# A change to a kernel

A Trainium2 kernel in raw Bass. Each change is traced through the code before it is run; then its result is given, and at the end why.

## The inputs

From the reference program:

~~~python
D_MODEL = 1024
BATCH = 1
SEQ = 512
DEPTH = 1
CHUNK = 64
Q_BLOCK = 128
NORM_EPS = 1e-6
MLA_HEADS = 8
MLA_Q_RANK = 384
MLA_KV_RANK = 256
MLA_NOPE = 64
MLA_ROPE = 32
MLA_QK_DIM = MLA_NOPE + MLA_ROPE
MLA_V = 64
ROPE_THETA = 10000.0
FOX_HEADS = 8
FOX_HEAD_DIM = 64
FOX_WIDTH = FOX_HEADS * FOX_HEAD_DIM
SSM_HEADS = 16
SSM_HEAD_DIM = 64
SSM_INNER = SSM_HEADS * SSM_HEAD_DIM
SSM_GROUPS = 2
SSM_STATE = 128
SSM_CONV = 4
SSM_XBC = SSM_INNER + 2 * SSM_GROUPS * SSM_STATE
D_FF = 2816
FFN_CONV = 3
N_BRANCH = 3
MLA_OUT = MLA_HEADS * MLA_V
MLA_IN = MLA_Q_RANK + MLA_KV_RANK + MLA_ROPE
FOX_IN = 3 * FOX_WIDTH + FOX_HEADS
SSM_IN = SSM_INNER + SSM_XBC + SSM_HEADS
GATE_IN = N_BRANCH * D_MODEL
D_IN = MLA_IN + FOX_IN + SSM_IN + GATE_IN
PLE_DIM = 256
BRANCH_WIDTH = D_MODEL // 2
N_BRANCH_2 = 4
SG_BLOCK = 128
SG_GROUPS = 4
SG_WIDTH = BRANCH_WIDTH
GLA_HEADS = 4
GLA_DK = 64
GLA_DV = BRANCH_WIDTH // GLA_HEADS
GLA_RANK = 16
GLA_TAU = 16.0
ATT_HEADS = 8
ATT_BAND = 9
def setup_inputs(seed=0):
    out = dict(first_inputs(seed))
    for name, value in second_inputs(seed + 1).items():
        if name != "x":
            out[name + "_2"] = value
    return out
def setup_inputs(seed=0):
    import zlib
    import numpy as np
    out = dict(_drawn_inputs(seed))
    spreads = {}
    factors = {'norm_mix_g': 3.041,
     'b_gate': 8.0,
     'mla_q_norm_g': 8.0,
     'mla_kv_norm_g': 8.0,
     'mla_q_gain': 8.0,
     'mla_k_gain': 8.0,
     'fox_q_gain': 8.0,
     'fox_k_gain': 8.0,
     'ssm_conv_b': 22.78,
     'ssm_D': 180.979,
     'ssm_norm_g': 20.242,
     'norm_ffn_g': 3.566,
     'ffn_conv_b': 7.219,
     'sg_ln_g_2': 42.073,
     'sg_ln_b_2': 172.765,
     'gla_b_a_2': 5.881,
     'gla_norm_g_2': 37.459,
     'conv_dw_b_2': 19.132,
     'conv_ln_g_2': 145.233,
     'conv_ln_b_2': 200.0,
     'b_gate_2': 29.6,
     'norm3_g_2': 200.0,
     'b_ple_gate_2': 200.0,
     'norm1_g_2': 2.783,
     'sg_b_2': 29.363,
     'gla_w_a2_2': 3.502,
     'att_rel_bias_2': 24.466,
     'norm2_g_2': 8.0,
     'p_2': 8.0,
     'w_ple_gate_2': 8.0,
     'w_ple_2': 8.0}
    for name, (base, spread) in spreads.items():
        noise = np.random.default_rng([zlib.crc32(name.encode()), seed]).standard_normal(out[name].shape)
        drawn = base * np.exp(spread * noise) if base else spread * noise
        out[name] = __import__('jax').numpy.asarray(drawn.astype(out[name].dtype))
    for name, factor in factors.items():
        out[name] = (out[name] * factor).astype(out[name].dtype)
    return out
~~~

## The kernel

This version passes the check below. Parts that the changes do not touch are left out, as marked.

~~~python
from contextlib import ExitStack
import numpy as np
import concourse.bass as bass
from concourse import mybir
F32 = mybir.dt.float32
F32R = mybir.dt.float32r
I32 = mybir.dt.int32
ALU = mybir.AluOpType
ACT = mybir.ActivationFunctionType
AX = mybir.AxisListType.X
P = 128
EPS = 1e-6
# ... lines 13 to 16 left out
def build(nc, A, out):
    S, DM = A["x"].shape[1:]
    NT = S // P
# ... lines 20 to 25 left out
    SH = A["ssm_D"].shape[1]
# ... lines 27 to 39 left out
        for cc in range(2):
# ... lines 41 to 45 left out
    SCAN_GATES = [[x] for x in order[2:11]]
# ... lines 47 to 50 left out
    with ExitStack() as ctx:
        def sb(name, shape, dt=F32):
            return ctx.enter_context(nc.sbuf_tensor(name, shape, dt))
        def sem(name):
            return ctx.enter_context(nc.semaphore(name))
# ... lines 56 to 74 left out
            arena_r = again.enter_context(nc.sbuf_tensor("arena_r", [P, AREA], F32R))
# ... lines 76 to 78 left out
        ident = sb("ident", [P, P])
        ones = sb("ones", [P, P])
        with ExitStack() as again:
            mask_r = again.enter_context(nc.sbuf_tensor("mask_r", [P, S], F32R))
# ... lines 83 to 97 left out
        drow = sb("drow", [P, SH])
        pick = sb("pick", [P, SH])
        unit = sb("unit", [P, 1], F32R)
        ps = [ctx.enter_context(nc.psum_tensor(f"ps{i}", [P, 512], F32)) for i in range(NB)]
        def split_at(off, *shape):
            return at(off, *shape, area=arena_r)
# ... lines 104 to 106 left out
        def split_rows(tag, n):
            if tag == "G1":
                if n < 2:
                    return split_beside(0, 4, S), split_beside(4 * S, 4, S)
                return split_at(16384, KT, S), split_at(20480, KT, S)
            return split_at(8192 + 2048 * (n % 2), 4, S), split_at(12288 + 2048 * (n % 2), 4, S)
        def whole_row(tag, n, k):
            if tag == "G1" and n == 2:
                return at(12288, NT, KT, P)[:, :, k, :]
            return at(2048 * n + k * S, S).rearrange("p (t i) -> p t i", t=NT)
        def gate_places(tag):
            if tag == "G1":
                return at(0, 1, 4, S), at(4096, KT, S), split_at(8192, KT, S), split_at(12288, KT, S)
            return at(20480, 2, 4, S), at(16384, KT, S), split_at(0, KT, S), split_at(4096, KT, S)
# ... lines 121 to 129 left out
        def plain(ap):
            return ap.bitcast(F32)
# ... lines 132 to 139 left out
        def bc(ap, shape):
            return ap.to_broadcast(shape)
# ... lines 142 to 176 left out
        diagonals_ready = sem("diagonals_ready")
# ... lines 178 to 196 left out
        act_ready = sem("act_ready")
        y_split = sem("y_split")
        sum_ready = sem("sum_ready")
        prod_ready = sem("prod_ready")
        merged_ready = sem("merged_ready")
        sgu_out = sem("sgu_out")
        conf_out = sem("conf_out")
        x_ready = sem("x_ready")
        h_ready = sem("h_ready")
        ssm_rows = sem("ssm_rows")
        ssm_exp = sem("ssm_exp")
        decay_ready = sem("decay_ready")
        mix_ready = sem("mix_ready")
        xdt_ready = sem("xdt_ready")
        yc_ready = sem("yc_ready")
        yn_ready = sem("yn_ready")
        rel_in = sem("rel_in")
        rel_tab = sem("rel_tab")
        rel_out = sem("rel_out")
        rel_tiles = sem("rel_tiles")
        load_in = sem("load_in")
        pool_zero = sem("pool_zero")
        gate_bias_ready = sem("gate_bias_ready")
        decay_sums_ready = sem("decay_sums_ready")
        decay_exps_ready = sem("decay_exps_ready")
        decayed_keys_ready = sem("decayed_keys_ready")
        gla_out_ready = sem("gla_out_ready")
        sgu_values_ready = sem("sgu_values_ready")
        sgu_weights_ready = sem("sgu_weights_ready")
        conv_centred = sem("conv_centred")
        conv_squared = sem("conv_squared")
        conv_added = sem("conv_added")
        conv_scaled = sem("conv_scaled")
        conv_root_ready = sem("conv_root_ready")
        xw_ready = sem("xw_ready")
        xd_ready = sem("xd_ready")
        ssm_rs = sem("ssm_rs")
        ple_gates_ready = sem("ple_gates_ready")
        rel_dram = nc.dram_tensor("rel_dram", [HEADS, 640], F32, kind="Internal").ap()
        col = {}
        place = []
        def param(name, ap, n):
            start = place[-1][1] + place[-1][2] if place else 0
            if start // P != (start + n - 1) // P:
# ... lines 241 to 299 left out
        slabs = []
        release = []
        stage_slabs = []
        XN, JUNK = 16384, 20480
        TAPS = A["conv_dw_w_2"].shape[1]
        FIRST_TAPS = 8
        TAP_ORDER = [(j, c) for cs in ((0, 1), (2, 3)) for j in range(FIRST_TAPS) for c in cs]
        TAP_ORDER += [(j, c) for j in range(FIRST_TAPS, TAPS) for c in range(4)]
        TAPS_SLAB, LAST_TAPS = 10, 10
        BIAS = 14336
        GLU, CONV = 23040, 6144
        first_params = [p for p in place if p[1] < P]
        slab_of = {}
        def use(eng, name):
            eng.wait_ge(pe_done, DONE[name])
            return ps[HOME[name][0]]
        def freed(ins, name):
            ins.then_inc(bank_free[HOME[name][0]], 1)
        def taken(eng, name):
# ... lines 319 to 324 stand in the diff
        @block.tensor
        def _(pe):
            parts = [0]
            def bank(name, counted=True, pinned=None, hold=False):
                if pinned is None:
                    pinned = ring.pop(0)
                    if not hold:
                        ring.append(pinned)
                HOME[name] = (pinned, uses[pinned])
                if counted:
                    DONE[name] = len(DONE) + 1
                slab_of[name] = len(slabs) - 1
                if uses[pinned]:
                    pe.wait_ge(bank_free[pinned], uses[pinned])
                uses[pinned] += 1
                return ps[pinned]
            ring, uses = list(range(NB)), [0] * NB
            def slab(kt, cols, *pieces):
                i = len(slabs)
# ... lines 344 to 353 left out
            def gemm_f(name, w, kt, c0, tiles, src, n0=0, between=None):
                for c in range(tiles):
                    b = bank((name, n0 + c))
                    for k in range(kt):
                        sl = slice(c0 + c * P, c0 + (c + 1) * P)
# ... lines 359 to 413 left out
            def gemm_f_by_halves(name, w, tiles, between=None):
                banks = [bank((name, c), counted=False) for c in range(tiles)]
                for half in range(2):
# ... lines 417 to 420 left out
                    cols = slice(half * S // 2, (half + 1) * S // 2)
# ... lines 422 to 429 left out
            def pair(off, tiles):
                return split_at(off, tiles, S), split_at(off + tiles * S, tiles, S)
# ... lines 432 to 436 left out
            def norm_half(half):
                tag, n, _ = norm_now
                pe.wait_ge(xn_ready, NT * n + 2 * half + 2)
                for i in range(KT // 2):
                    b = bank((tag, half, i))
                    for k in (2 * i, 2 * i + 1):
                        for t in range(2):
                            tr = pe.transpose(b[:, (k % 2) * 2 * P + t * P:(k % 2) * 2 * P + (t + 1) * P],
                                              at(XN, NT, DM)[:, 2 * half + t, k * P:(k + 1) * P], ident[:, :])
                    tr.then_inc(pe_done, 1)
            def attention(tags, first, lhs, rhs, v, p, pts, ready, beside_scores=None):
                ring[:] = [b for b in ring if b != PAIR_BANK]
                steps = len(tags) * STEPS
                def turns(step):
                    tag, j, pair, t = step_of(tags, step)
                    for r in (2 * j, 2 * j + 1):
# ... lines 453 to 455 left out
                        for kb in range(t + 1):
                            tr = pe.transpose(b[:, (c + kb) * P:(c + kb + 1) * P],
                                              weights(p, r)[:, kb * P:(kb + 1) * P], ident[:, :])
# ... lines 459 to 508 left out
            def turn_head(tag, which, h, src, d):
                b = bank((tag, which, h))
                for t in range(NT):
                    tr = pe.transpose(b[0:d, t * P:(t + 1) * P], src[:, t, h, 0:d], ident[:, :])
# ... lines 513 to 517 left out
            def pe_init():
                pe.wait_ge(consts, 1)
                pe.wait_ge(gain_in, 16)
                pe.transpose(bank("gain")[:, 0:KT], rows[0:KT, 0, :], ident[0:KT, 0:KT]).then_inc(pe_done, 1)
            def pe_mla():
                def first_parameters():
                    pe.wait_ge(first_params_in, 16 * (len(first_params) - 1))
                    pe.transpose(bank(("par", 0))[:, 0:P], rows[:, 0, :], ident[:, :]).then_inc(pe_done, 1)
                for i in range(2):
# ... lines 527 to 532 left out
                    if i == 0:
                        pe.wait_ge(params_in, 16 * (len(place) - len(first_params)))
                        for j in range(1, NPAR):
                            b = bank(("par", j))
                            pe.transpose(b[:, 0:P], rows[:, j, :], ident[:, :]).then_inc(pe_done, 1)
# ... lines 538 to 544 left out
                for t in range(NT):
                    tr = pe.transpose(b[:, t * ROPE:(t + 1) * ROPE], at(1024, S)[0:ROPE, t * P:(t + 1) * P],
                                      ident[0:ROPE, 0:ROPE])
# ... lines 548 to 551 left out
                for j, k in enumerate((0, 3)):
                    for t in range(NT):
                        mm = pe.matmul(b[:, 4 * j + t:4 * j + t + 1], sq[:, k, t * P:(t + 1) * P],
                                       ones[:, 0:1], start=True, stop=True)
# ... lines 556 to 574 left out
                for t in range(NT):
                    tr = pe.transpose(b[:, t * HEADS:(t + 1) * HEADS], Fc[0:HEADS, t * P:(t + 1) * P],
                                      ident[0:HEADS, 0:HEADS])
# ... lines 578 to 599 left out
            def pe_ssm():
                acc = at(21512, 3, S)
                full = A["w_in"][0].rearrange("(k p) n -> p k n", p=P)
                def turn_conv(c):
# ... lines 604 to 606 left out
                    for t in range(NT):
                        tr = pe.transpose(b[:, t * P:(t + 1) * P], src[:, t * P:(t + 1) * P], ident[:, :])
# ... lines 609 to 614 left out
                for t in range(NT):
                    tr = pe.transpose(b[:, t * P:(t + 1) * P], SS[:, t * P:(t + 1) * P], ident[:, :])
                tr.then_inc(pe_done, 1)
                b = bank("cdec")
                for t in range(NT):
                    mm = pe.matmul(b[:, t * SH:(t + 1) * SH], EB[0:SH, t, :], ident[0:SH, 0:SH],
# ... lines 621 to 630 left out
                for x in PRE_GATES:
                    gate_slab("G1", *x)
                BC, Bt = at(16384, 4, S), at(18432, NT, 256)
                xdt, xw, St, M = at(20480, DM), at(21504, DM), at(22528, DM), at(23552, 2, 4, P)
                pe.wait_ge(act_ready, 12)
                def yturn(t):
                    for half in range(2):
                        b = bank(("yT", t, half))
                        pe.wait_ge(yn_ready, t + 1)
                        for k in range(4):
                            tr = pe.transpose(b[:, k * P:(k + 1) * P],
                                              at(12288, NT, DM)[:, t, (4 * half + k) * P:(4 * half + k + 1) * P],
                                              ident[:, :])
                        tr.then_inc(pe_done, 1)
                for t in range(NT):
                    tok = slice(t * P, (t + 1) * P)
                    b = bank(("cb", t))
                    for g in range(2):
                        mm = pe.matmul(b[:, g * P:(g + 1) * P], BC[:, g, tok], BC[:, 2 + g, tok],
# ... lines 650 to 660 stand in the diff
                        for g in range(2):
                            b = bank(("yo", t, g))
                            pe.matmul(b[:, :], BC[:, 2 + g, tok], St[:, g * 512:(g + 1) * 512],
                                      start=True, stop=True).then_inc(pe_done, 1)
                    if t < NT - 1:
                        for g in range(2):
                            b = bank(("up", t, g))
                            if g == 0:
                                pe.wait_ge(xw_ready, t + 1)
                            pe.matmul(b[:, :], Bt[:, t, g * P:(g + 1) * P], xw[:, g * 512:(g + 1) * 512],
                                      start=True, stop=True).then_inc(pe_done, 1)
                    arow(0)
                    for n, kind, cc, j in SCAN_GATES[2 * t]:
                        gate_slab("G1", n, kind, cc, j, lambda: arow(1))
                    pe.wait_ge(xdt_ready, t + 1)
                    for q in range(4):
                        if q % 2 == 0:
                            b = bank(("yd", t, q // 2))
                        pe.wait_ge(mix_ready, 4 * t + q + 1)
# ... lines 680 to 687 left out
                        if q == 1:
# ... lines 689 to 693 left out
                            for n, kind, cc, j in SCAN_GATES[2 * t + 1]:
                                gate_slab("G1", n, kind, cc, j, small_products)
                for n, kind, cc, j in SCAN_GATES[2 * NT]:
                    gate_slab("G1", n, kind, cc, j)
# ... lines 698 to 719 left out
            def branches(tag):
                if tag == "G1":
# ... lines 722 to 726 left out
            def pe_gates1():
                for n, kind, cc, j in REST_GATES:
                    gate_slab("G1", n, kind, cc, j)
# ... lines 730 to 763 left out
            def pe_band():
# ... lines 765 to 773 left out
                def part(h):
                    return slice(64 * (h % 2), 64 * (h % 2) + 64)
# ... lines 776 to 779 left out
            def pe_gla():
# ... lines 781 to 801 left out
                for c in range(2):
                    b = bank(("kd", c))
                    for t in range(NT):
                        tr = pe.transpose(b[:, t * P:(t + 1) * P], kd[:, c, t * P:(t + 1) * P], ident[:, :])
# ... lines 806 to 808 left out
                def updates(c0):
                    taken(pe, ("kd", 1))
                    taken(pe, ("gv", NT - 1, 0))
                    for c in range(c0, c0 + 4, 2):
                        two = [bank(("upd", c)), bank(("upd", c + 1))]
                        for pair in range(2):
                            for j in range(2):
                                rs = slice(64 * j, 64 * j + 64)
                                mm = pe.matmul(two[j][:, pair * 256:(pair + 1) * 256],
                                               kz[rs, c // 2, j, pair * P:(pair + 1) * P],
                                               v[rs, c // 2, pair * 256:(pair + 1) * 256], start=True, stop=True)
# ... lines 820 to 860 left out
                for t in range(NT):
                    pe.wait_ge(gla_out_ready, t + 1)
                    for k in range(4):
                        tr = pe.transpose(banks[k][:, t * P:(t + 1) * P], o[:, t, k * P:(k + 1) * P], ident[:, :])
                        if t == NT - 1:
                            tr.then_inc(pe_done, 1)
            def pe_sgu():
# ... lines 868 to 871 left out
                for g in range(4):
                    tr = pe.transpose(b[:, g * P:(g + 1) * P], sw[:, g, :], ident[:, :])
# ... lines 874 to 896 left out
            def column_sums(name, src, nth):
                b = bank(name)
                pe.wait_ge(conv_added, nth)
                pe.matmul(b[:, :], ones[:, :], src, start=True, stop=True).then_inc(pe_done, 1)
# ... lines 901 to 908 left out
            def pe_ple():
                pt, pin = pair(0, 2), at(7168, NT, 256)
                for half in range(2):
                    gemm_t_long("pg", A["w_ple_gate_2"][0].rearrange("(k p) n -> p k n", p=P), 512 * half, hnt, half,
                                between=(lambda t: norm_half(1) if t == 1 else None) if half == 0 else None)
                    if half == 0:
                        pe.wait_ge(load_in, 16 * 7)
                        for k in range(2):
                            b = bank(("pT", k))
                            for t in range(NT):
                                tr = pe.transpose(b[:, t * P:(t + 1) * P], pin[:, t, k * P:(k + 1) * P], ident[:, :])
# ... lines 920 to 946 left out
        def _(sp):
            def parameters():
# ... lines 949 to 959 left out
                sp.dma_start(hb[96:96 + SH, 1:2], A["ssm_dt_bias"].rearrange("l h -> h l"), allow_slow_non_contiguous=True).then_inc(small_in, 16)
                sp.dma_start(hb[0:SH, 2:3], A["ssm_A_log"].rearrange("l h -> h l"), allow_slow_non_contiguous=True).then_inc(small_in, 16)
# ... lines 962 to 994 left out
        def _(pool):
            chain = [0]
            def link(ins):
                chain[0] += 1
                ins.then_inc(pool_chain, 1)
                pool.wait_ge(pool_chain, chain[0])
# ... lines 1001 to 1010 left out
            def pool_init():
# ... lines 1012 to 1014 left out
                link(pool.memset(ident[:, :], 0.0))
                link(pool.affine_select(out=ident[:, :], in_=ident[:, :], compare_op=ALU.not_equal, fill=1.0,
                                        base=0, pattern=[[-1, P]], channel_multiplier=1))
                link(pool.memset(ones[:, :], 1.0))
                link(pool.affine_select(out=tri[:, :], in_=ones[:, :], compare_op=ALU.is_ge, fill=0.0,
                                        base=0, pattern=[[1, P]], channel_multiplier=-1))
                chunk_mask()
                pool.memset(hb[:, 6:7], EPS)
                for i in range(ROPE // 2):
                    last = pool.memset(invf[:, i:i + 1], float(np.float32(1.0) / np.float32(
                        np.float32(10000.0) ** (np.float32(2 * i) / np.float32(ROPE)))))
                last.then_inc(consts, 1)
            def pool_ssm():
                pool.memset(at(19456, S), 0.0).then_inc(pool_zero, 1)
                pool.memset(at(20480, 2, 516)[:, :, 0:3], 0.0).then_inc(pool_zero, 1)
                xt, xw = at(12288, NT, DM), at(21504, DM)
                TS = at(19968, NT, P)
                HQ = [P, SH, HD]
                def hv(ap):
                    return ap.rearrange("p (h d) -> p h d", d=HD)
                taken(pool, ("xtok", 9))
                taken(pool, "ss")
                pool.wait_ge(act_ready, 12)
# ... lines 1038 to 1052 stand in the diff
                        if t > 0:
                            use(pool, ("up", t - 1, 1))
                        pool.tensor_tensor(hv(xw), hv(x), bc(TS[:, t, 64:64 + SH].unsqueeze(2), HQ), ALU.mult)\
                            .then_inc(xw_ready, 1)
                    pool.wait_ge(xdt_ready, t + 1)
                    if t < NT - 1:
# ... lines 1059 to 1065 stand in the diff
                    pool.wait_ge(sums_inverted, first + step + 1)
                    s = 2 * (step % STEPS) + 1
                    pool.tensor_scalar(weights(p, s), weights(p, s), rowinv[:, s:s + 1], None, ALU.mult)\
                        .then_inc(odd_weights_ready, 1)
            def pool_ffn1():
                pool.memset(at(12288, 4, 516)[:, :, 0:2], 0.0).then_inc(pool_zero, 1)
            def pool_gla():
                pool.memset(at(16384, NT, 2, 256), 0.0).then_inc(pool_zero, 1)
                pool.memset(at(8192, 4, S), 0.0).then_inc(pool_zero, 1)
            def pool_norm1():
                pool.wait_ge(rel_tab, 1)
                pool.dma_start(rel_dram, at(512, 640)[0:HEADS, :]).then_inc(rel_out, 16)
                pool.wait_ge(rel_out, 16)
            def pool_convin():
                taken(pool, ("ai", NT - 1, 3))
                link(pool.memset(mask[:, :], 0.0))
                pool.memset(mask[64:P, S - 64:S], -NEG).then_inc(mask_ready, 1)
                pool.wait_ge(mask_ready, 3)
                bias = at(BIAS, HEADS, 512)
# ... lines 1085 to 1094 left out
        def _(act):
# ... lines 1096 to 1098 left out
            def split(upto):
                while made[0] < min(upto + 1, len(slabs)):
                    j = made[0]
                    n = slabs[j][0] * slabs[j][1]
                    act.wait_ge(slab_in[j % RING], 16 * loaded(j))
                    act.activation(WH[:, j % RING, 0:n], W[:, j % RING, 0:n], ACT.Copy).then_inc(slab_hi, 1)
                    made[0] += 1
            def split_piece(j, q):
                assert made[0] == j
                n = slabs[j][0] * slabs[j][1] // 4
                sl = slice(q * n, q * n + n)
# ... lines 1110 to 1119 left out
            def link(ins):
                chain[0] += 1
                ins.then_inc(act_chain, 1)
                act.wait_ge(act_chain, chain[0])
# ... lines 1124 to 1137 left out
            def act_norm(n, gain, tag=None):
                def evict(half):
                    cols = slice(half * S // 2, (half + 1) * S // 2)
# ... lines 1141 to 1162 left out
                act.activation(hb[:, 7:8], ones[:, 0:1], ACT.Sqrt)
# ... lines 1164 to 1195 left out
            def act_mla():
                cg, sq = split_at(2048, 5, S), at(15360, 5, S)
                taken(act, ("par", 0))
                for i in range(5):
# ... lines 1200 to 1203 left out
                    if i == 1:
                        split(slab_of["c", 2] + 1)
                        act.wait_ge(cos_arg, 1)
                        act.activation(hb[0:SH, 5:6], hb[0:SH, 2:3], ACT.Exp)
                        act.activation(cosin[:, :, :, :], cosin[:, :, :, :], ACT.Sin).then_inc(cos_done, 1)
                b = result(("c", 5))
                freed(act.activation(at(1024, S)[0:96 + SH, :], b[0:96 + SH, :], ACT.Copy), ("c", 5))
# ... lines 1211 to 1222 left out
                for half in range(2):
                    for t in range(NT):
                        b = result(("ukv", t, half))
                        bv = b[:, :].rearrange("p (h d) -> p h d", h=4)
                        hs = slice(4 * half, 4 * half + 4)
# ... lines 1228 to 1264 left out
                act.activation(at(6144, S)[0:SH, :], at(1024, S)[96:96 + SH, :], ACT.Identity, bias=hb[96:96 + SH, 1:2],
# ... lines 1266 to 1281 left out
            def act_ssm():
                SZ = at(8192, NT, DM)
                raw, acc, BC = at(20480, 2, 516), at(21512, 3, S), at(16384, 4, S)
                SS, w = at(19456, S), at(24576, S)[0:SH, :]
# ... lines 1286 to 1288 left out
                softplus(at(6144, S)[0:SH, :], at(6656, S)[0:SH, :])
                rows_high("G1", 0)
                act.wait_ge(ssm_rows, 1)
                for t in range(NT):
                    tok = slice(t * P, (t + 1) * P)
                    act.activation(w[:, tok], SS[0:SH, tok], ACT.Exp, scale=-1.0,
                                   bias=SS[0:SH, (t + 1) * P - 1:(t + 1) * P])
                act.activation(SS[96:96 + SH, :], SS[0:SH, :], ACT.Exp).then_inc(ssm_exp, 1)
# ... lines 1297 to 1313 left out
                for x in PRE_GATES:
                    gate_out("G1", *x)
                tmp, xt = at(24576, 2, 512), at(12288, NT, DM)
                def decay(i):
                    taken(act, ("ai", i // 4, i % 4))
                    act.activation(tmp[:, i % 2, :], tmp[:, i % 2, :], ACT.Exp).then_inc(decay_ready, 1)
                def sum_squares(t):
                    act.wait_ge(x_ready, t + 1)
                    act.activation(SZ[:, t, :], xt[:, t, :], ACT.Square, accum_out=stat[:, t:t + 1])\
                        .then_inc(ssq_ready, 1)
                    root(stat[:, t:t + 1])
                def scale(t):
                    act.wait_ge(ssm_rs, t + 1)
                    act.activation(xt[:, t, :], xt[:, t, :], ACT.Copy, scale=stat[:, t:t + 1]).then_inc(yn_ready, 1)
                for t in range(NT):
                    if t > 0:
                        sum_squares(t - 1)
                    decay(4 * t)
                    if t > 0:
                        scale(t - 1)
                    decay(4 * t + 1)
# ... lines 1335 to 1340 stand in the diff
                    if t == 2:
                        rows_high("G1", 1)
                sum_squares(NT - 1)
                scale(NT - 1)
                for n, kind, cc, j in SCAN_GATES[2 * NT]:
                    gate_out("G1", n, kind, cc, j)
            GATES = {"G1": ("b_gate", 0, 3), "G2": ("b_gate2", KT, 4)}
            def rows_high(tag, n):
                kt = 8 if (tag, n) == ("G1", 2) else 4
                before = n - 2 if tag == "G2" else 0 if (tag, n) == ("G1", 1) else -1
                if before >= 0:
                    result(((tag, "b", before, 1), 3))
                if (tag, n) == ("G1", 2):
                    taken(act, ("yT", NT - 1, 1))
                ys = split_rows(tag, n)[0]
                for k in range(kt):
                    act.activation(in_tiles(ys[:, k, :]), whole_row(tag, n, k), ACT.Copy).then_inc(hi_ready, 1)
            def gate_out(tag, n, kind, cc, j):
                bname, sums, count = GATES[tag]
# ... lines 1360 to 1362 left out
                if kind == "g":
                    if (tag, n, cc, j) == ("G1", 0, 0, 0):
# ... lines 1365 to 1372 left out
                cs = range(4) if (tag, n) != ("G1", 2) else (2 * j, 2 * j + 1)
# ... lines 1374 to 1379 left out
            def act_gates1():
                for n, kind, cc, j in REST_GATES:
                    if (n, kind, cc, j) == (2, "g", 0, 0):
                        rows_high("G1", 2)
                        taken(act, (("G1", "b", 1, 1), 3))
                        xr = A["x"][0].rearrange("(t p) d -> p t d", p=P)
                        act.dma_start(X[:, :, :], xr).then_inc(x_again, 16)
                    gate_out("G1", n, kind, cc, j)
# ... lines 1388 to 1396 left out
            def act_ffn1(i0, i1):
                raw, acc, p, hh = at(12288, 2, 2, 516), at(14352, 2, 2, S), at(16400, 2, S), split_at(0, i1 - i0, S)
# ... lines 1399 to 1433 left out
            def act_gla():
# ... lines 1435 to 1464 left out
                for c in range(2):
                    b = result(("gqk", c))
                    for j in range(2):
                        rs = slice(64 * j, 64 * j + 64)
                        ins = act.activation(qz[rs, 2 * c + j, :], b[rs, :], ACT.Copy, scale=64 ** -0.5)
# ... lines 1470 to 1527 left out
            def act_ff2(i0, i1):
                r, hh = at(16384, 3, S), split_at(0, 16, S)
# ... lines 1530 to 1540 left out
            def act_ple():
# ... lines 1542 to 1545 left out
                pt = split_at(0, 2, S)
# ... lines 1547 to 1577 left out
        def _(dve):
# ... lines 1579 to 1582 left out
            def split(upto):
                while made[0] < min(upto + 1, len(slabs)):
                    j = made[0]
                    n = slabs[j][0] * slabs[j][1]
                    dve.wait_ge(slab_hi, j + 1)
                    dve.tensor_tensor(WL[:, j % RING, 0:n], W[:, j % RING, 0:n], plain(WH[:, j % RING, 0:n]),
                                      ALU.subtract).then_inc(slab_lo, 1)
                    made[0] += 1
            pieces = [0]
            def split_piece(j, q, high_made=False):
                assert made[0] == j
                n = slabs[j][0] * slabs[j][1] // 4
                sl = slice(q * n, q * n + n)
# ... lines 1596 to 1600 left out
                ins = dve.tensor_tensor(WL[:, j % RING, sl], W[:, j % RING, sl], plain(WH[:, j % RING, sl]),
# ... lines 1602 to 1614 left out
            def low_of_product(dst, name, scale, hi):
                split(slab_of[name] + 1)
                high()
                freed(dve.scalar_tensor_tensor(dst, ps[HOME[name][0]][:, :], scale, plain(hi), ALU.mult,
                                               ALU.subtract), name)
            def link(ins):
                chain[0] += 1
                ins.then_inc(dve_chain, 1)
                dve.wait_ge(dve_chain, chain[0])
# ... lines 1624 to 1630 left out
            def dve_tables():
# ... lines 1632 to 1639 left out
                link(dve.tensor_tensor(angle[:, 0], bc(posf[:, :].unsqueeze(2), [P, NT, H2]),
                                       bc(invf[:, :].unsqueeze(1), [P, NT, H2]), ALU.mult))
# ... lines 1642 to 1667 left out
                dve.tensor_scalar(hb[0:SH, 4:5], hb[0:SH, 5:6], -1.0, None, ALU.mult).then_inc(par_ready, 1)
# ... lines 1669 to 1673 left out
            def dve_norm(n, gain, tag=None):
                def lows(half, k0=0, k1=KT):
                    cols = slice(half * S // 2, (half + 1) * S // 2)
                    for k in range(k0, k1):
# ... lines 1678 to 1681 left out
                        ins = dve.scalar_tensor_tensor(
                            HL[:, k, cols], ps[HOME[name][0]][:, k % 2 * 256:k % 2 * 256 + 256], pcol(gain, k),
                            plain(HH[:, k, cols]), ALU.mult, ALU.subtract)
# ... lines 1685 to 1766 left out
            def head_norm(T, sq, d, col0, nth):
# ... lines 1768 to 1773 left out
                link(dve.tensor_tensor(Tv, Tv, bc(st.unsqueeze(2), [P, 32, d]), ALU.mult))
            def rope(T, gain, tmp):
                H2 = ROPE // 2
                Tv = T.rearrange("p t h d -> p (t h) d")
                link(dve.tensor_tensor(Tv[:, :, NOPE:DQ], Tv[:, :, NOPE:DQ],
                                       bc(gain[:, :].unsqueeze(1), [P, 32, ROPE]), ALU.mult))
                x1, x2 = T[:, :, :, NOPE:NOPE + H2], T[:, :, :, NOPE + H2:DQ]
                c = bc(cosin[:, 0].unsqueeze(2), [P, NT, HEADS, H2])
                s = bc(cosin[:, 1].unsqueeze(2), [P, NT, HEADS, H2])
# ... lines 1783 to 1789 left out
            def dve_rel_table():
# ... lines 1791 to 1793 left out
                dve.tensor_copy(e8[:, 0:255], bc(r8[:, 319:320], [HEADS, 255]))
                dve.tensor_copy(e8[:, 255:575], r8[:, ::-1])
                dve.tensor_copy(e8[:, 575:640], bc(r8[:, 0:1], [HEADS, 65])).then_inc(rel_tab, 1)
            def dve_mla():
                Q, K = at(7168, NT, HEADS, DQ), at(10240, NT, HEADS, DQ)
                ch, cl = split_at(2048, 5, S), split_at(2048 + 5 * S, 5, S)
# ... lines 1800 to 1813 left out
                freed(dve.tensor_copy(K[:, :, :, NOPE:DQ],
                                     bc(b[:, 0:NT * ROPE].rearrange("p (t d) -> p t d", t=NT).unsqueeze(2),
# ... lines 1816 to 1848 left out
                dve.tensor_tensor_scan(a, bc(ones[0:HEADS, 0:1], [HEADS, S]), v, 0.0, ALU.mult, ALU.subtract)\
# ... lines 1850 to 1883 left out
            def fox_scale(T, col0):
# ... lines 1885 to 1888 left out
                dve.tensor_tensor(Tv, Tv, bc(st.unsqueeze(2), [P, 32, HD]), ALU.mult).then_inc(heads_ready, 1)
# ... lines 1890 to 1893 left out
            def dve_turn(tag, dst, d, gcol):
                for h in range(HEADS):
                    dve_turn_head(tag, h, dst, d, gcol)
            def dve_ssm():
                raw, acc = at(20480, 2, 516), at(21512, 3, S)
                xt, Bt = at(12288, NT, DM), at(18432, NT, 256)
                SS, EB = at(19456, S), at(25088, NT, P)
                v, a = at(6144, S)[0:SH, :], at(6656, S)[0:SH, :]
                w = at(24576, S)[0:SH, :]
                split(slab_of["z", 0, 1] - 1)
                rows_low("G1", 0)
                dve.wait_ge(soft_ready, 2)
                dve.wait_ge(pool_zero, 1)
                link(dve.scalar_tensor_tensor(v, v, 0.0, a, ALU.max, ALU.add))
                link(dve.tensor_copy(SS[32:32 + SH, :], v))
                link(dve.tensor_scalar(a, v, hb[0:SH, 4:5], None, ALU.mult))
                for t in range(NT):
                    tok = slice(t * P, (t + 1) * P)
                    ins = dve.tensor_tensor_scan(SS[0:SH, tok], bc(ones[0:SH, 0:1], [SH, P]), a[:, tok], 0.0,
# ... lines 1913 to 1925 stand in the diff
                dve.tensor_copy(SS[64:64 + SH, :], w).then_inc(ssm_rows, 1)
                last = dve.tensor_copy(EB[0:SH, :, :],
                                       bc(SS[96:96 + SH, :].rearrange("p (t l) -> p t l", t=NT)[:, :, P - 1:P],
                                          [SH, NT, P]))
                last.then_inc(ssm_rows, 1)
                split(slab_of["z", 0, 1])
                TS, CD = at(19968, NT, P), stat2[:, 0:NT * SH]
                split(slab_of["z", 0, 1] + 1)
                b = use(dve, "ss")
                freed(dve.tensor_copy(TS, b[:, :].rearrange("p (t f) -> p t f", t=NT)), "ss")
                b = use(dve, "cdec")
                freed(dve.tensor_copy(CD, b[:, 0:NT * SH]), "cdec")
                def take(c):
                    b = use(dve, ("xtok", c))
                    src = b[:, :].rearrange("p (t f) -> p t f", t=NT)
                    dst = xt[:, :, c * P:(c + 1) * P] if c < 8 else Bt[:, :, (c - 8) * P:(c - 7) * P]
                    freed(dve.tensor_copy(dst, src), ("xtok", c))
                for c in range(12):
                    copied(("xbc", c))
# ... lines 1945 to 1958 left out
                for x in PRE_GATES:
                    gate_sum("G1", *x)
# ... lines 1961 to 1969 left out
                HQ = [P, SH, HD]
# ... lines 1971 to 1980 left out
                def keep(t):
                    for half in range(2):
                        b = use(dve, ("yT", t, half))
                        freed(dve.tensor_tensor(xt[:, t, half * 512:(half + 1) * 512].rearrange("p (k i) -> p k i", k=4),
                                                b[:, :].rearrange("p (k i) -> p k i", k=4),
                                                bc(pcol("ssm_g", 4 * half, 4).unsqueeze(2), [P, 4, P]), ALU.mult),
                              ("yT", t, half))
                for t in range(NT):
# ... lines 1989 to 1991 left out
                    dve.tensor_tensor(hv(xdt), hv(x), bc(TS[:, t, 32:32 + SH].unsqueeze(2), HQ), ALU.mult)\
                        .then_inc(xdt_ready, 1)
                    b = use(dve, ("cb", t))
                    freed(dve.tensor_tensor(cbm, b[:, 0:2 * P].rearrange("p (g i) -> p g i", g=2),
                                           bc(tri[:, :].unsqueeze(1), [P, 2, P]), ALU.mult), ("cb", t))
                    if t > 0:
                        variance(t - 1)
                    def diff(q):
                        i = 4 * t + q
                        b = use(dve, ("ai", t, q))
                        for j in range(4):
                            sl = slice(j * P, (j + 1) * P)
                            ins = dve.tensor_scalar(tmp[:, i % 2, sl], b[:, sl], TS[:, t, 4 * q + j:4 * q + j + 1],
                                                    0.0, ALU.subtract, ALU.min)
                        freed(ins, ("ai", t, q))
                    def mix(q):
# ... lines 2008 to 2012 left out
                        dve.tensor_tensor(M[:, q % 2], tmp[:, i % 2, :].rearrange("p (h i) -> p h i", h=4),
                                          bc(cbm[:, q // 2:q // 2 + 1, :], [P, 4, P]), ALU.mult)\
# ... lines 2015 to 2020 left out
                    if t > 0:
                        for g in range(2):
                            hs = slice(8 * g, 8 * g + 8)
                            b = use(dve, ("yo", t, g))
                            freed(dve.tensor_tensor(hv(xsc[:, :]), hv(b[:, :]),
                                                   bc(TS[:, t, 96 + 8 * g:104 + 8 * g].unsqueeze(2), [P, 8, HD]),
                                                   ALU.mult), ("yo", t, g))
                            taken(dve, ("yo", t, g))
                            link(dve.tensor_tensor(x[:, g * 512:(g + 1) * 512], x[:, g * 512:(g + 1) * 512],
                                                   xsc[:, :], ALU.add))
                    if t < NT - 1:
                        for g in range(2):
                            sl = slice(g * 512, (g + 1) * 512)
                            b = use(dve, ("up", t, g))
                            if t > 0:
                                taken(dve, ("up", t - 1, g))
                                link(dve.tensor_tensor(hv(St[:, sl]), hv(St[:, sl]),
                                                       bc(CD[:, t * SH + 8 * g:t * SH + 8 * g + 8].unsqueeze(2),
                                                          [P, 8, HD]), ALU.mult))
                                ins = dve.tensor_tensor(St[:, sl], St[:, sl], b[:, :], ALU.add)
                            else:
                                ins = dve.tensor_copy(St[:, sl], b[:, :])
                            freed(ins, ("up", t, g))
                    mix(0)
                    diff(1)
                    mix(1)
                    for n, kind, cc, j in SCAN_GATES[2 * t]:
# ... lines 2048 to 2053 stand in the diff
                        sl = slice(half * 512, (half + 1) * 512)
                        b = use(dve, ("yd", t, half))
                        freed(dve.tensor_tensor(x[:, sl], x[:, sl], b[:, :], ALU.add), ("yd", t, half))
                    diagonal(0)
                    for n, kind, cc, j in SCAN_GATES[2 * t + 1]:
                        gate_sum("G1", n, kind, cc, j)
                    if t == 2:
                        rows_low("G1", 1)
                    if t > 0:
                        keep(t - 1)
                    if t == 0:
                        taken(dve, ("z", NT - 1, 1))
                    diagonal(1)
                    taken(dve, ("yd", t, 1))
                    dve.tensor_tensor(x, x, SZ[:, t, :], ALU.mult).then_inc(x_ready, 1)
                variance(NT - 1)
                reciprocal(NT - 1)
                for n, kind, cc, j in SCAN_GATES[2 * NT]:
                    gate_sum("G1", n, kind, cc, j)
                keep(NT - 1)
            GATES = {"G1": 3, "G2": 4}
            def rows_low(tag, n):
                kt = 8 if (tag, n) == ("G1", 2) else 4
                yh, yl = split_rows(tag, n)
                for k in range(kt):
                    high()
                    dve.tensor_tensor(in_tiles(yl[:, k, :]), whole_row(tag, n, k), in_tiles(plain(yh[:, k, :])),
                                      ALU.subtract).then_inc(y_split, 1)
            def gate_sum(tag, n, kind, cc, j):
# ... lines 2083 to 2087 left out
                def merged_low(k):
                    high()
                    dve.tensor_tensor(ml[:, k, :], MG[:, k, :], plain(mh[:, k, :]), ALU.subtract)\
                        .then_inc(merged_ready, 1)
                cs = range(4) if (tag, n) != ("G1", 2) else (2 * j, 2 * j + 1)
# ... lines 2093 to 2110 left out
            def dve_gates1():
                for n, kind, cc, j in REST_GATES:
                    if (n, kind, cc, j) == (2, "g", 0, 0):
                        rows_low("G1", 2)
                    gate_sum("G1", n, kind, cc, j)
# ... lines 2116 to 2121 left out
            def add(tag, t, half):
                b = result((tag, t, half))
                sl = slice(half * 512, (half + 1) * 512)
# ... lines 2125 to 2129 left out
            def dve_ffn1(i0, i1):
                raw, acc, p = at(12288, 2, 2, 516), at(14352, 2, 2, S), at(16400, 2, S)
                hh, hl = split_at(0, i1 - i0, S), split_at((i1 - i0) * S, i1 - i0, S)
                for i in range(i0, i1 + 2):
# ... lines 2134 to 2153 left out
                    if i - 2 >= i0:
                        high()
                        dve.tensor_tensor(hl[:, i - 2 - i0, :], p[:, i % 2, :], plain(hh[:, i - 2 - i0, :]),
# ... lines 2157 to 2169 left out
            def dve_gla():
# ... lines 2171 to 2177 left out
                for c in range(2):
                    for j in range(8):
                        sl = slice(64 * j, 64 * j + 64)
                        ins = dve.tensor_tensor_scan(cum[:, c, sl], bc(ones[:, 0:1], [P, 64]), la[:, c, sl], 0.0,
# ... lines 2182 to 2198 left out
                for c in range(2):
                    b = use(dve, ("kd", c))
                    bv = b[:, :].rearrange("p (t f) -> p t f", t=NT)
                    for j in range(2):
                        rs = slice(64 * j, 64 * j + 64)
                        ins = dve.tensor_copy(kz[rs, :, j, c * P:(c + 1) * P], bv[rs, :, :])
# ... lines 2205 to 2209 left out
                def updates(c0):
                    for c in range(c0, c0 + 4):
# ... lines 2212 to 2214 left out
                        for pair in range(2):
                            for j in range(2):
                                rs = slice(64 * j, 64 * j + 64)
                                u = b[rs, pair * 256 + j * P:pair * 256 + (j + 1) * P]
                                if c == 0:
                                    ins = dve.tensor_copy(st[rs, c, pair, :], u)
                                else:
                                    ins = dve.scalar_tensor_tensor(
                                        st[rs, c, pair, :], st[rs, c - 1, pair, :],
                                        stat2[rs, 8 + 8 * pair + c:9 + 8 * pair + c], u, ALU.mult, ALU.add)
                        freed(ins, ("upd", c))
                sq, o, r = at(10240, NT, 512), at(22528, NT, 512), at(12288, NT, 512)
                def head_norms(t):
# ... lines 2228 to 2232 left out
                    link(dve.tensor_tensor(ov, ov, bc(st.unsqueeze(2), [P, 4, P]), ALU.mult))
# ... lines 2234 to 2245 left out
            def dve_sgu():
# ... lines 2247 to 2267 left out
                link(dve.tensor_tensor(v, v, bc(g.unsqueeze(1), [P, NT, 512]), ALU.mult))
                dve.tensor_tensor(v, v, bc(bb.unsqueeze(1), [P, NT, 512]), ALU.add).then_inc(sgu_values_ready, 1)
# ... lines 2270 to 2272 left out
                for k in range(4):
                    b = use(dve, ("mx", k))
                    freed(dve.tensor_tensor(tmp.rearrange("p (t i) -> p t i", t=NT),
                                           b[:, :].rearrange("p (t i) -> p t i", t=NT),
                                           bc(sb_[:, k:k + 1, :], [P, NT, P]), ALU.add), ("mx", k))
# ... lines 2278 to 2325 left out
            def dve_conv_norm():
                y, rs = at(CONV, 4, S), at(11776, S)
                b = use(dve, "cvar")
                freed(dve.tensor_scalar(rs, b[:, :], 1.0 / 512, EPS, ALU.mult, ALU.add), "cvar")
                dve.wait_ge(conv_root_ready, 1)
                link(dve.reciprocal(rs, rs))
                for c in range(4):
                    dve.tensor_tensor(y[:, c, :], y[:, c, :], rs, ALU.mult).then_inc(conv_scaled, 1)
            def dve_ff2(i0, i1):
                r, p = at(16384, 3, S), at(17920, 2, S)
                hh, hl = split_at(0, 16, S), split_at(16 * S, 16, S)
                for n in range(2 * i0, 2 * i1):
# ... lines 2338 to 2345 left out
                    dve.tensor_tensor(hl[:, k, :], p[:, n % 2, :], plain(hh[:, k, :]), ALU.subtract)\
                        .then_inc(h_ready, 1)
            def dve_ple():
                bias, g, gs, tmp = at(2048, DM), at(4096, 2, 512), at(12288, 2, NT, 512), at(5120, 512)
                th, tl = split_at(0, 2, S), split_at(2 * S, 2, S)
# ... lines 2351 to 2363 left out
                for t in range(NT):
                    for half in range(2):
                        sl = slice(half * 512, half * 512 + 512)
# ... lines 2367 to 2407 left out
~~~

## The check

Each version is built for the chip and then run in the instruction-level simulator with its race detector on. The run must end, and the outputs must be finite and agree with the reference within bounds. A version can fail by a data race, a semaphore race, a deadlock, NaN or inf, wrong values, a read of memory that it has not written, or a refusal by the build. The simulator fills memory that was never written with NaN and refuses most reads of bytes that still belong to an earlier tile. The race detector takes semaphore waits and drains, with what follows from them, as order. Queue order serves between TensorE's matmuls and transposes, except in the row-tile case below; on another engine it does not order a compute instruction's write after an earlier compute instruction's read, whatever the distance. It also counts as data races, when nothing orders them, two engines on one PSUM bank and 32-partition quadrant, reads included; two matmuls from different row tiles of one tiling mode into one bank and quadrant; and two Pool instructions in which different Q7 cores both read or both write the same 16 partitions, the cores being counted from each operand's start partition. A wait on an engine's compute instruction covers its earlier compute instructions. Most reads of SBUF or PSUM bytes last written under another tensor's name are refused, padding included.

## Change 1, to the kernel above

~~~diff
--- before.py
+++ after.py
@@ -319,6 +319,9 @@
             eng.wait_ge(bank_free[HOME[name][0]], HOME[name][1] + 1)
         def loaded(i):
             return sum(len(slabs[j][2]) for j in range(i % RING, i + 1, RING))
+        def scan_slab(t):
+            n, kind, cc, j = SCAN_GATES[2 * t + 1][0]
+            return slab_of[("G1", kind, n, cc), 2 * j if kind == "g" else 0]
         NORMS = {0: 0, 1: 1, 2: 2, 3: 3, 4: 4, "final": 5}
         SSQ = {0: 0, "ssm": 4, 1: 8, 2: 12, 3: 16, 4: 20, "final": 24}
         block = ctx.enter_context(nc.Block())
@@ -650,11 +653,9 @@
                                        start=True, stop=True)
                     mm.then_inc(pe_done, 1)
                     def arow(q):
-                        i = 4 * t + q
-                        rs = slice(64 * (i % 2), 64 * (i % 2) + 48)
                         b = bank(("ai", t, q))
-                        pe.wait_ge(diagonals_ready, i + 1)
-                        pe.matmul(b[:, :], bc(unit[rs, 0:1], [48, P]), split_at(19456, S)[rs, :],
+                        pe.wait_ge(diagonals_ready, 4 * t + q + 1)
+                        pe.matmul(b[:, :], bc(unit[:, 0:1], [P, P]), split_at(19456, S),
                                   start=True, stop=True).then_inc(pe_done, 1)
                     if t > 0:
                         taken(pe, ("up", t - 1, 1))
@@ -1038,15 +1039,14 @@
                 pool.wait_ge(small_in, 16 * 7)
                 def diagonal(i):
                     t, q = divmod(i, 4)
-                    rs = slice(64 * (i % 2), 64 * (i % 2) + 48)
-                    if i >= 2:
-                        use(pool, ("ai", (i - 2) // 4, (i - 2) % 4))
+                    rs = slice(0, 48)
+                    if i >= 1:
+                        use(pool, ("ai", (i - 1) // 4, (i - 1) % 4))
                     pool.tensor_tensor(split_at(19456, 4, P)[rs], bc(plain(mask_r[rs, t * P:(t + 1) * P]).unsqueeze(1), [48, 4, P]),
                                        bc(pick[rs, 4 * q:4 * q + 4].unsqueeze(2), [48, 4, P]), ALU.mult)\
                         .then_inc(diagonals_ready, 1)
                     pool.wait_ge(diagonals_ready, i + 1)
                 diagonal(0)
-                diagonal(1)
                 for t in range(NT):
                     x = xt[:, t, :]
                     if t < NT - 1:
@@ -1059,7 +1059,7 @@
                         pool.wait_ge(xw_ready, t + 1)
                     pool.tensor_tensor(hv(x), hv(x), bc(drow[:, :].unsqueeze(2), HQ), ALU.mult).then_inc(xd_ready, 1)
                     pool.wait_ge(xd_ready, t + 1)
-                    for i in range(4 * t + 2, min(4 * t + 6, 4 * NT)):
+                    for i in range(4 * t + 1, min(4 * t + 5, 4 * NT)):
                         diagonal(i)
             def attention(first, steps, p):
                 for step in range(steps):
@@ -1335,6 +1335,7 @@
                     for n, kind, cc, j in SCAN_GATES[2 * t]:
                         gate_out("G1", n, kind, cc, j)
                     decay(4 * t + 2)
+                    split(scan_slab(t) + 2)
                     decay(4 * t + 3)
                     for n, kind, cc, j in SCAN_GATES[2 * t + 1]:
                         gate_out("G1", n, kind, cc, j)
@@ -1913,13 +1914,11 @@
                                                  ALU.mult, ALU.add)
                 ins.then_inc(ssm_rows, 1)
                 dve.wait_ge(ssm_rows, 1)
-                dve.tensor_copy(unit[:, :], ones[:, 0:1])
-                for r in (0, 64):
-                    dve.tensor_tensor(pick[r:r + 48, :], ident[r:r + 48, r:r + SH],
-                                      ident[r:r + 48, r + 32:r + 32 + SH], ALU.add)
+                link(dve.memset(plain(unit[:, :]), 0.0))
+                dve.tensor_copy(unit[0:48, :], ones[0:48, 0:1])
+                dve.tensor_tensor(pick[0:48, :], ident[0:48, 0:SH], ident[0:48, 32:32 + SH], ALU.add)
                 link(dve.tensor_copy(mask_r[0:48, :], SS[0:48, :]))
                 link(dve.tensor_tensor(mask_r[32:48, :], SS[0:SH, :], plain(mask_r[0:SH, :]), ALU.subtract))
-                dve.tensor_copy(mask_r[64:112, :], plain(mask_r[0:48, :]))
                 split(slab_of["z", 0, 1] - 1)
                 dve.wait_ge(ssm_exp, 1)
                 link(dve.tensor_tensor(w, w, v, ALU.mult))
@@ -2048,6 +2047,7 @@
                         gate_sum("G1", n, kind, cc, j)
                     diff(2)
                     mix(2)
+                    split(scan_slab(t) + 2)
                     diff(3)
                     mix(3)
                     def diagonal(half):
~~~

### Trace

1. Hunks in order.
- Helper `scan_slab(t)`: looks up a slab index for the first gate of `SCAN_GATES[2t+1]`.
- `arow(q)`: contraction widened from 48 rows (base 0 or 64) to all 128 rows of `unit` and `split_at(19456, S)`; still waits for `diagonals_ready` at 4t+q+1.
- Pool `diagonal(i)`: always rows 0:48, gated on `("ai", i-1)` instead of i-2. The prologue call `diagonal(1)` is removed.
- Pool loop: range moves from 4t+2..4t+5 to 4t+1..4t+4.
- ACT and DVE: each gets `split(scan_slab(t) + 2)`.
- DVE setup: `unit` zeroed through `plain`, rows 0:48 set to one, `pick` and `mask_r` built for rows 0:48 only.

2. Diagonal counts. Before the loop, i=0 gives 1. Trip t=0 makes i=1,2,3,4, count 5. Trip t=2 makes 9..12, count 13. Trip t=3 makes 13,14,15 (min with 16), count 16. `arow` wants 1..4 in trip 0 and 13..16 in trip 3. Every value is reached, and all increments come from Pool, which waits for each one. The semaphore is consistent.

3. Does Pool overwrite a diagonal while the PE still reads it? There is one slot, rows 0:48 of 19456..19967. `use(pool, ("ai", (i - 1) // 4, (i - 1) % 4))` waits for the PE's completion of the previous row product, for every i >= 1. For i=1 that is ai(0,0), for i=4 ai(0,3), for i=15 ai(3,2). `diagonal(0)` follows `taken(pool, "ss")`, and bank "ss" is freed by DVE only after the PE's transpose of SS. The write-after-read is ordered.

4. Can later production of diagonal 4t+1 close a cycle? Pool first needs `xdt_ready` t+1, which DVE gives near the start of trip t, and for t=1,2 also up(t-1,1), issued in the PE's previous trip. In trip 0, the PE's up(0,0) waits for `xw_ready` 1, which Pool gives before `xdt_ready`. Then `arow(0)` uses diagonal 0, already present; Pool proceeds to 1, needing only ai(0,0). For t=1, diagonal 4 was made at the end of Pool's trip 0 after ai(0,3). No cycle appears in the printed waits.

5. `pick` and `mask_r`. The columns `ident[0:48, 0:SH]` plus `ident[0:48, 32:32+SH]`, SH=16, select head h on rows h and 32+h. `mask_r[0:48]` is written, linked, then rows 32:48 receive SS minus its rounded value. High and low halves are present. Rows 64:112 of `mask_r` lose their copy, but Pool now reads only rs = 0:48. `pick` is read for 0:48 only. These reads are covered.

6. `unit`. The memset covers all 128 rows of the tensor `unit` (a bitcast of the same tensor), is linked, and the copy sets 0:48. All 128 rows have been written under the name `unit`, with the write-after-write ordered by the `dve_chain` wait. The PE reaches it after `diagonals_ready`, which follows Pool's wait for DVE's later release of "ss". Order holds. Whether the builder demands a rounded producer for a float32r stationary operand is not stated by the Trainium skill.

7. Moving operand: who wrote rows 48:128 of `split_at(19456, S)`? `split_at` returns `at(..., area=arena_r)`, so the tensor named is `arena_r`. The diagonal writer is `split_at(19456, 4, P)[rs]` with rs = 0:48, giving 4*128 = 512 columns, the whole width but only 48 rows. Nothing in the diff writes the other 80 rows.

8. What are those 80 rows' last writes? `pool.memset(at(19456, S), 0.0)` covers all 128 rows through plain `at`, the fp32 view used without `area=arena_r`. Then `SS = at(19456, S)`: DVE writes rows 64:80 (`SS[64:64 + SH]`), ACT writes rows 96:112 (`SS[96:96 + SH]`). All of these are under the fp32 arena's name, not `arena_r`. So the values are finite, and multiplying by zero in `unit` would give the right sum. The values raise no numerical question.

9. Could a later split write cover rows 48:128 under `arena_r`? The "ss" transpose still reads the full SS under its fp32 name, and no printed write touches these bytes under `arena_r` until then. Afterwards the printed scan-phase layouts put BC at 16384..18431, Bt at 18432..19455, TS at 19968 onward, and gate areas at 0, 4096, 8192 and 12288. None touches 19456..19967. The placement of `split_beside` is left out; `rows_high("G1", 0)` that uses it runs before `ssm_rows` is waited for, thus before SS rows 64:80 and 96:112 are written. Those rows at least keep the fp32 name at the first `arow(0)`.

10. Does the passing code cross names? The old product read rs rows 0:48 or 64:112, exactly the rows that `diagonal` had just written under `arena_r`. Elsewhere, VectorE's subtractions read split data through `plain(hh...)`, a bitcast of the split tensor itself. The new product is the crossing: the check refuses most reads of bytes last written under another tensor's name. Zero weights do not stop the operand from being read. This occurs at t=0, q=0.

11. Added splits. ACT calls `split(scan_slab(t)+2)` after `decay(4t+2)`, DVE after `mix(2)`; DVE waits for `slab_hi`, which ACT produces without needing `mix(2)`'s successor. Whether slab s+2 can be loaded before slab s is released depends on RING and `small_products`, both left out. It comes after ai(0,2), hence later than the first `arow(0)`.

12. Weighing. Slot reuse, counts, masks and `unit` close. The read in step 10 is certain on any schedule and precedes any possible trouble from the splits. A refusal over the float32r producer is less supported. The forecast is a refused read in the first widened row product; residual doubt lies in how strictly the two overlaid arena views count as separate names.

Verdict before the run: it reads memory that it has not written, or goes out of bounds (chance of passing: 17 in 100).

### Result

The version read memory that it had not written, or went out of bounds.

~~~text
RuntimeError: Attempt to read data for sbuf tensor arena_r (id: 13) accessed memory that's potentially conflicting with
  - arena (line 53, 
~~~

## Trying a fix

Steps 7 to 10 found it: `arena_r` (id 13) is what `split_at(19456, S)` reads on 128 rows, while rows 48:128 were last written under `arena`, whose own line number in the cut message is 53. Pool must write them as `arena_r` once "ss" is taken.

~~~diff
--- before.py
+++ after.py
@@ -1047,4 +1047,5 @@
                         .then_inc(diagonals_ready, 1)
                     pool.wait_ge(diagonals_ready, i + 1)
+                link(pool.memset(plain(split_at(19456, S)), 0.0))
                 diagonal(0)
                 for t in range(NT):
~~~

The memset gives all 128 rows finite zeros under `arena_r`. It follows `taken(pool, "ss")`, so the old readers are done; `link` orders it before `diagonal(0)`, whose increment releases the first `arow`. Later diagonals touch only rows 0:48. The remaining risk is an unseen absolute wait on `pool_chain`, or trouble in the added slab splits, whose ring depth is not printed. A pass is the likelier result. Chance of passing: 83 in 100.

The patched version passed the check.

The run confirms that the zeros under `arena_r` end the refused read, with no second fault behind it; it was not run on a chip. The patch removes the ownership fault and gives up none of the change, at the price of one Pool memset and its wait. It only quiets the check: the added rows meet zeros in `unit` with or without it, so, if the old values are finite, the sum is the same. "Pool must write them" is too strong: DVE could write them between `b = use(dve, "ss")` and the release of "ss", which `taken(pool, "ss")` awaits.

## Why change 1 failed

The check's rule decides: most reads of bytes last written under another tensor's name are refused, this matmul's among them, whatever weights they meet. Before the change, `arow` read only the 48 rows that `diagonal` had just written.

On a chip the old rows hold written values, zeros or `SS` data. If finite, they contribute nothing against the zeros in `unit[48:128]`. The name rule belongs to the checker, so a chip would likely compute the same sum (not run).

The trace in hindsight. The forecast was right, by the right cause. Steps 7, 8 and 10 decided it, and they hold: 128 - 48 = 80 rows that `diagonal` leaves alone. Recounted: 1, 5, 13 and 16 diagonals, columns 19456 to 19967, and the ranges of BC, Bt and TS all hold. Step 9 leaned on the left-out `split_beside` but confined its claim to rows 64:80 and 96:112, which are written later. The result settles the doubt in step 12 about the two overlaid views: they count as separate names. The patched version keeps the one-slot scheme, `unit` and the added splits, so the doubts in steps 6 and 11 raised no fault under this check.

To carry over. When a read is widened, even to rows of a matmul operand that meet zero weights, check for all the added bytes who wrote them last and under which tensor name, especially where two tensors overlay one area.
